# One more FFN row tile per block moved from plain to Winograd products, with GpSimd forming the first weight sums and the weight slots remapped

A Trainium2 kernel in raw Bass, reviewed for correctness before it was run.

## The reference

~~~python
import math
import jax, jax.numpy as jnp
from jax import lax
import numpy as np
D_MODEL = 1024
BATCH = 1
SEQ = 512
DEPTH = 1
DEC_BATCH = 8
DEC_SEQ = 16
PAST_LEN = 1024
CHUNK = 64
GM_CHUNK = 128
GM_HEADS = 8
GM_HEAD_DIM = 128
GM_WIDTH = GM_HEADS * GM_HEAD_DIM
SSD_HEADS = 16
SSD_HEAD_DIM = 64
SSD_WIDTH = SSD_HEADS * SSD_HEAD_DIM
SSD_GROUPS = 2
SSD_STATE = 128
CONV_W = 4
CONV_DIM = SSD_WIDTH + 2 * SSD_GROUPS * SSD_STATE
D_MIX = GM_WIDTH + SSD_WIDTH
D_IN_PROJ = 2 * GM_WIDTH + SSD_WIDTH + CONV_DIM + SSD_HEADS
D_FF = 2816
N_MOD = 9
EPS = 1e-6
kernel_name = "hymba_gmlp_ssd_macaron_adaln_stream"
def rmsnorm(x, g):
    xf = x.astype(jnp.float32)
    y = xf * lax.rsqrt(jnp.mean(xf * xf, axis=-1, keepdims=True) + EPS)
    return (y * g.astype(jnp.float32)).astype(x.dtype)
def modulate(h, shift, scale):
    return h * (1 + scale[:, None, :]) + shift[:, None, :]
def swiglu(h, w1, w2):
    g, u = jnp.split(h @ w1, 2, axis=-1)
    return (jax.nn.silu(g) * u) @ w2
def chunk_gmlp(u, v, norm_g, ws, bias):
    bsz, t_len, _ = u.shape
    L = min(GM_CHUNK, t_len)
    nc = t_len // L
    u = jax.nn.gelu(u)
    vf = jax.nn.gelu(v).astype(jnp.float32).reshape(bsz, t_len, GM_HEADS, GM_HEAD_DIM)
    mu = jnp.mean(vf, axis=-1, keepdims=True)
    vc = vf - mu
    var = jnp.mean(vc * vc, axis=-1, keepdims=True)
    vn = (vc * lax.rsqrt(var + EPS)).reshape(bsz, t_len, GM_WIDTH)
    vn = (vn * norm_g.astype(jnp.float32)).astype(u.dtype)
    mask = jnp.tril(jnp.ones((L, L), dtype=bool))
    wm = jnp.where(mask, ws[:, :L, :L], 0.0)
    vb = vn.reshape(bsz, nc, L, GM_HEADS, GM_HEAD_DIM)
    mixed = jnp.einsum('hts,bcshd->bcthd', wm, vb) + bias[:, :L].T[:, :, None]
    return u * mixed.reshape(bsz, t_len, GM_WIDTH), vn
def causal_conv(xbc, buf, w, b):
    t_len = xbc.shape[1]
    xp = jnp.concatenate([buf.astype(xbc.dtype), xbc], axis=1)
    y = sum(xp[:, k:k + t_len] * w[k] for k in range(CONV_W)) + b
    return jax.nn.silu(y), xp[:, t_len:]
def ssd_scan(x, dt, a, bm, cm, h0):
    f32 = jnp.float32
    bsz, t_len = x.shape[:2]
    L = min(CHUNK, t_len)
    nc = t_len // L
    hg = SSD_HEADS // SSD_GROUPS
    xr = x.astype(f32).reshape(bsz, nc, L, SSD_GROUPS, hg, SSD_HEAD_DIM)
    dtr = dt.astype(f32).reshape(bsz, nc, L, SSD_GROUPS, hg)
    br = bm.astype(f32).reshape(bsz, nc, L, SSD_GROUPS, SSD_STATE)
    cr = cm.astype(f32).reshape(bsz, nc, L, SSD_GROUPS, SSD_STATE)
    a_cum = jnp.cumsum(dtr * a.astype(f32).reshape(SSD_GROUPS, hg), axis=2)
    xdt = xr * dtr[..., None]
    ac = jnp.transpose(a_cum, (0, 1, 3, 4, 2))
    mask = jnp.tril(jnp.ones((L, L), dtype=bool))
    seg = ac[..., :, None] - ac[..., None, :]
    decay = jnp.exp(jnp.where(mask, seg, -jnp.inf))
    cb = jnp.einsum('bclgn,bcsgn->bcgls', cr, br)
    y_diag = jnp.einsum('bcgls,bcghls,bcsghp->bclghp', cb, decay, xdt)
    decay_states = jnp.exp(a_cum[:, :, -1:] - a_cum)
    states = jnp.einsum('bcsgn,bcsgh,bcsghp->bcghpn', br, decay_states, xdt)
    chunk_decay = jnp.exp(a_cum[:, :, -1])
    h0r = h0.astype(f32).reshape(bsz, SSD_GROUPS, hg, SSD_HEAD_DIM, SSD_STATE)
    def step(h, inp):
        st, dec = inp
        return dec[..., None, None] * h + st, h
    h_final, h_prev = lax.scan(step, h0r, (jnp.swapaxes(states, 0, 1), jnp.swapaxes(chunk_decay, 0, 1)))
    h_prev = jnp.swapaxes(h_prev, 0, 1)
    y_off = jnp.einsum('bclgn,bclgh,bcghpn->bclghp', cr, jnp.exp(a_cum), h_prev)
    y = (y_diag + y_off).reshape(bsz, t_len, SSD_HEADS, SSD_HEAD_DIM)
    return y, h_final.reshape(bsz, SSD_HEADS, SSD_HEAD_DIM, SSD_STATE)
def hybrid_mixer(h, ssm0, conv0, w_in, gm_norm_g, gm_ws, gm_b, conv_w, conv_b,
                 dt_bias, a_log, d_skip, ssd_norm_g, w_out):
    f32 = jnp.float32
    bsz, t_len, _ = h.shape
    proj = h @ w_in
    s1 = GM_WIDTH
    s2 = 2 * GM_WIDTH
    s3 = s2 + SSD_WIDTH
    s4 = s3 + CONV_DIM
    u, v, z, xbc, dt_raw = jnp.split(proj, [s1, s2, s3, s4], axis=-1)
    gm_out, gm_v = chunk_gmlp(u, v, gm_norm_g, gm_ws, gm_b)
    xbc_c, conv_new = causal_conv(xbc, conv0, conv_w, conv_b)
    xs, bm, cm = jnp.split(xbc_c, [SSD_WIDTH, SSD_WIDTH + SSD_GROUPS * SSD_STATE], axis=-1)
    xs = xs.reshape(bsz, t_len, SSD_HEADS, SSD_HEAD_DIM)
    dt = jax.nn.softplus(dt_raw.astype(f32) + dt_bias.astype(f32))
    a = -jnp.exp(a_log.astype(f32))
    y, ssm_new = ssd_scan(xs, dt, a,
                          bm.reshape(bsz, t_len, SSD_GROUPS, SSD_STATE),
                          cm.reshape(bsz, t_len, SSD_GROUPS, SSD_STATE), ssm0)
    y = y + d_skip.astype(f32)[:, None] * xs.astype(f32)
    y = y.reshape(bsz, t_len, SSD_WIDTH) * jax.nn.silu(z.astype(f32))
    y = rmsnorm(y, ssd_norm_g).astype(h.dtype)
    out = jnp.concatenate([gm_out, y], axis=-1) @ w_out
    return out, ssm_new.astype(ssm0.dtype), conv_new, gm_v
def run_trunk(x, c, ssm_init, conv_init, keep_v, w_ada, b_ada, norm_g, ffn_w1, ffn_w2, w_in,
              gm_norm_g, gm_ws, gm_b, conv_w, conv_b, dt_bias, a_log, d_skip, ssd_norm_g,
              w_out, final_norm_g, w_ada_final, b_ada_final):
    sc = jax.nn.silu(c)
    ssm_out, conv_out, v_out = [], [], []
    for l in range(DEPTH):
        mod = sc @ w_ada[l] + b_ada[l]
        sh1, sc1, g1, sh2, sc2, g2, sh3, sc3, g3 = jnp.split(mod, N_MOD, axis=-1)
        hn = modulate(rmsnorm(x, norm_g[l, 0]), sh1, sc1)
        x = x + 0.5 * g1[:, None, :] * swiglu(hn, ffn_w1[l, 0], ffn_w2[l, 0])
        hn = modulate(rmsnorm(x, norm_g[l, 1]), sh2, sc2)
        m, ssm_l, conv_l, v_l = hybrid_mixer(hn, ssm_init[l], conv_init[l], w_in[l], gm_norm_g[l],
                                             gm_ws[l], gm_b[l], conv_w[l], conv_b[l], dt_bias[l],
                                             a_log[l], d_skip[l], ssd_norm_g[l], w_out[l])
        x = x + g2[:, None, :] * m
        hn = modulate(rmsnorm(x, norm_g[l, 2]), sh3, sc3)
        x = x + 0.5 * g3[:, None, :] * swiglu(hn, ffn_w1[l, 1], ffn_w2[l, 1])
        ssm_out.append(ssm_l)
        conv_out.append(conv_l)
        if keep_v:
            v_out.append(v_l)
    shf, scf = jnp.split(sc @ w_ada_final + b_ada_final, 2, axis=-1)
    y = modulate(rmsnorm(x, final_norm_g), shf, scf)
    v_stack = jnp.stack(v_out) if keep_v else None
    return y, jnp.stack(ssm_out), jnp.stack(conv_out), v_stack
def setup_inputs(seed: int = 0) -> dict:
    key = jax.random.key(seed)
    ks = jax.random.split(key, 25)
    f32 = jnp.float32
    def nrm(k, shape, s):
        return jax.random.normal(k, shape, f32) * s
    dt0 = jnp.exp(jax.random.uniform(ks[17], (DEPTH, SSD_HEADS), f32, math.log(1e-3), math.log(1e-1)))
    return {
        "x_prompt": nrm(ks[0], (BATCH, SEQ, D_MODEL), 1.0),
        "x_sample": nrm(ks[1], (DEC_BATCH, DEC_SEQ, D_MODEL), 1.0),
        "state_ssm": nrm(ks[2], (DEPTH, DEC_BATCH, SSD_HEADS, SSD_HEAD_DIM, SSD_STATE), 0.1),
        "state_conv": nrm(ks[3], (DEPTH, DEC_BATCH, CONV_W - 1, CONV_DIM), 0.5),
        "c_prompt": nrm(ks[4], (BATCH, D_MODEL), 1.0),
        "c_sample": nrm(ks[5], (DEC_BATCH, D_MODEL), 1.0),
        "w_ada": nrm(ks[6], (DEPTH, D_MODEL, N_MOD * D_MODEL), 0.5 * D_MODEL ** -0.5),
        "b_ada": nrm(ks[7], (DEPTH, N_MOD * D_MODEL), 0.02),
        "norm_g": 1.0 + nrm(ks[8], (DEPTH, 3, D_MODEL), 0.02),
        "ffn_w1": nrm(ks[9], (DEPTH, 2, D_MODEL, 2 * D_FF), D_MODEL ** -0.5),
        "ffn_w2": nrm(ks[10], (DEPTH, 2, D_FF, D_MODEL), D_FF ** -0.5),
        "w_in": nrm(ks[11], (DEPTH, D_MODEL, D_IN_PROJ), D_MODEL ** -0.5),
        "gm_norm_g": 1.0 + nrm(ks[12], (DEPTH, GM_WIDTH), 0.02),
        "gm_ws": nrm(ks[13], (DEPTH, GM_HEADS, GM_CHUNK, GM_CHUNK), GM_CHUNK ** -0.5),
        "gm_b": 1.0 + nrm(ks[14], (DEPTH, GM_HEADS, GM_CHUNK), 0.02),
        "conv_w": nrm(ks[15], (DEPTH, CONV_W, CONV_DIM), CONV_W ** -0.5),
        "conv_b": nrm(ks[16], (DEPTH, CONV_DIM), 0.02),
        "dt_bias": dt0 + jnp.log(-jnp.expm1(-dt0)),
        "a_log": jnp.log(jax.random.uniform(ks[18], (DEPTH, SSD_HEADS), f32, 1.0, 16.0)),
        "d_skip": 1.0 + nrm(ks[19], (DEPTH, SSD_HEADS), 0.1),
        "ssd_norm_g": 1.0 + nrm(ks[20], (DEPTH, SSD_WIDTH), 0.02),
        "w_out": nrm(ks[21], (DEPTH, D_MIX, D_MODEL), D_MIX ** -0.5),
        "final_norm_g": 1.0 + nrm(ks[22], (D_MODEL,), 0.02),
        "w_ada_final": nrm(ks[23], (D_MODEL, 2 * D_MODEL), 0.5 * D_MODEL ** -0.5),
        "b_ada_final": nrm(ks[24], (2 * D_MODEL,), 0.02),
    }
def reference(x_prompt, x_sample, state_ssm, state_conv, c_prompt, c_sample, w_ada, b_ada, norm_g,
              ffn_w1, ffn_w2, w_in, gm_norm_g, gm_ws, gm_b, conv_w, conv_b, dt_bias, a_log, d_skip,
              ssd_norm_g, w_out, final_norm_g, w_ada_final, b_ada_final):
    params = (w_ada, b_ada, norm_g, ffn_w1, ffn_w2, w_in, gm_norm_g, gm_ws, gm_b, conv_w, conv_b,
              dt_bias, a_log, d_skip, ssd_norm_g, w_out, final_norm_g, w_ada_final, b_ada_final)
    bp = x_prompt.shape[0]
    ssm0 = jnp.zeros((DEPTH, bp, SSD_HEADS, SSD_HEAD_DIM, SSD_STATE), state_ssm.dtype)
    conv0 = jnp.zeros((DEPTH, bp, CONV_W - 1, CONV_DIM), state_conv.dtype)
    y_prompt, ssm_prompt, conv_prompt, _ = run_trunk(x_prompt, c_prompt, ssm0, conv0, False, *params)
    y_sample, ssm_sample, conv_sample, gm_v_sample = run_trunk(x_sample, c_sample, state_ssm, state_conv,
                                                               True, *params)
    return (y_prompt, y_sample, ssm_prompt, conv_prompt, ssm_sample, conv_sample, gm_v_sample)
_drawn_inputs = setup_inputs
def setup_inputs(seed=0):
    import zlib
    import numpy as np
    out = dict(_drawn_inputs(seed))
    spreads = {}
    factors = {'gm_norm_g': 8.398,
     'gm_b': 46.035,
     'd_skip': 5.295,
     'ssd_norm_g': 32.939,
     'final_norm_g': 2.875,
     'b_ada_final': 2.833}
    for name, (base, spread) in spreads.items():
        noise = np.random.default_rng([zlib.crc32(name.encode()), seed]).standard_normal(out[name].shape)
        drawn = base * np.exp(spread * noise) if base else spread * noise
        out[name] = __import__('jax').numpy.asarray(drawn.astype(out[name].dtype))
    for name, factor in factors.items():
        out[name] = (out[name] * factor).astype(out[name].dtype)
    return out
~~~

## The kernel before

This version passed the check below.

Parts that the change does not touch are left out, as marked.

~~~python
from contextlib import ExitStack
import concourse.bass as bass
from concourse import mybir
F32 = mybir.dt.float32
F32R = mybir.dt.float32r
ACT = mybir.ActivationFunctionType
ALU = mybir.AluOpType
AX = mybir.AxisListType
P = 128
D_MODEL = 1024
SEQ = 512
DEC_BATCH = 8
DEC_SEQ = 16
TOK = SEQ + DEC_BATCH * DEC_SEQ
HALF = TOK // 2
BANK = 512
TT = TOK // P
ST = TT - 1
KD = D_MODEL // P
NSTR = 1 + DEC_BATCH
GRP = TOK // DEC_SEQ
D_FF = 2816
FF_TILES = D_FF // P
PARTS = (4, 4, 4, 4, 3, 3)
PART0 = (0, 4, 8, 12, 16, 19)
PLAIN = 3
KQ = KD // 2
WB = KQ * P
SLOTS = 7
HEADS = 16
HDIM = 64
NSTATE = 128
SSD_G = 2
QUAD = 32
HG = HEADS // SSD_G
CONV_W = 4
CONV_DIM = D_MODEL + 2 * SSD_G * NSTATE
CT = CONV_DIM // P
DT_AT = CT - 2
XT_ = D_MODEL // P
D_IN = 4 * D_MODEL + 2 * SSD_G * NSTATE + HEADS
COL_U, COL_V, COL_Z, COL_X = 0, D_MODEL, 2 * D_MODEL, 3 * D_MODEL
COL_DT = D_IN - QUAD
N_MOD = 9
MODT = (N_MOD + 2) * KD
EPS = 1e-6
HP = HEADS * HDIM // P
PAD_P = SEQ + CONV_W - 1
PAD_S = DEC_SEQ + CONV_W - 1
PAD = PAD_P + DEC_BATCH * PAD_S
CONV_N = PAD - (CONV_W - 1)
TAIL = NSTR * (CONV_W - 1)
R_NORM, R_FINAL, R_SSDN, R_CW, R_CB = 0, 24, 32, 40, 40 + CONV_W * CT
N_PAR = R_CB + CT
MIX_AT = 4
H0_RING = 4
DECAY_ACT = 2
YO_AT, WITHIN_AT = 6, 5
STATE_KEEP = 4
Y_LAG = 3
PAIR = 2 * DEC_SEQ
ADA_COLS = 2 * P
ADA_FIRST = 2 * D_MODEL // ADA_COLS
FIRST_CHUNK = (0, 4, 2, 6, 1, 5, 3, 7)
FIRST_RAW = (2, 3, 4, 0, 1, 2, 3, 4)
FIRST_TILE = (0, 1, 4, 5, 2, 3, 6, 7)
FIRST_ROWS = {0: (0, 1), 1: (2, 3), 2: (4,), 3: (5,), 4: (6, 7)}
FIRST_COLS = {0: (0, 1), 1: (2, 3), 3: (4, 5), 4: (6, 7)}
ADA_MAIN = N_MOD * D_MODEL // ADA_COLS
ADA_ALL = (N_MOD + 2) * D_MODEL // ADA_COLS
DUOS = (ADA_ALL - ADA_FIRST) // 2
DUO_GAP = (12, 14)
def trunk_program(nc, x_prompt, x_sample, state_ssm, state_conv, c_prompt, c_sample, w_ada, b_ada, norm_g,
# ... lines 74 to 77 left out
    def sb(name, shape, dt=F32, stack=None):
        return (stack or top).enter_context(nc.sbuf_tensor(name, shape, dt))
    def ps(name, cols):
        return top.enter_context(nc.psum_tensor(name, [P, cols], F32))
    def sem(name):
        return top.enter_context(nc.semaphore(name))
# ... lines 84 to 86 left out
    wbuf = ExitStack()
    raw = [sb("raw0", [P, 4 * WB], stack=wbuf)]
    slots = [sb(f"slot{i}", [P, 2 * WB], F32R, wbuf) for i in range(4)]
    wbuf.close()
    wraw = [sb(f"wraw{i}", [P, KD * P]) for i in range(2)]
# ... lines 92 to 202 left out
    U_X = 0
    U_Z = U_X + CT
    U_V = U_Z + KD
    U_OG = U_V + 2 * KD
    U_OY = U_OG + KD
    U_END = U_OY + KD
# ... lines 209 to 293 left out
    HALF_ROWS = [(h, c) for h in range(2) for c in range(ST)] + [(h, ST) for h in range(2)]
    z_bank_of = lambda f: pC if f == KD - 1 else pB
    R_TURNS = 8
# ... lines 297 to 307 left out
    CBLK = DEC_BATCH * PAIR
# ... lines 309 to 353 left out
    wada = w_ada[0].rearrange("(k p) n -> p k n", p=P)
    wadaf = w_ada_final.rearrange("(k p) n -> p k n", p=P)
    ws_t = gm_ws[0].rearrange("h t s -> t h s")
    h0_d = state_ssm[0].rearrange("b (j h) p n -> j (h p) b n", h=2)
    h1_d = ssm_sample[0].rearrange("b (j h) p n -> j (h p) b n", h=2)
    hp_d = ssm_prompt[0, 0].rearrange("(j h) p n -> (h p) j n", h=2)
    N_PAIR = FF_TILES
    PART_OF = [part for part, kh in enumerate(PARTS) for _ in range(kh)]
    BLK_PAIR, BLK_DOWN, JOB_PAIR, JOB_DOWN, JOB_END = [], [], [], [], []
    for part, kh in enumerate(PARTS):
        for _ in range(kh):
            BLK_PAIR.append(JOB_END[-1] if JOB_END else 0)
            JOB_PAIR.append(len(JOB_END))
            JOB_END.append(BLK_PAIR[-1] + (4 if len(BLK_PAIR) <= PLAIN else SLOTS))
        BLK_DOWN.append(JOB_END[-1])
        JOB_DOWN.append(len(JOB_END))
        JOB_END += [BLK_DOWN[-1] + KQ, BLK_DOWN[-1] + KD]
    NB, JOBS = JOB_END[-1], len(JOB_END)
    SLOT0, RAW0 = (2, 4), (0, 1)
    BLOCK = {}
    for p, b in enumerate(BLK_PAIR):
        for j in range(4 if p < PLAIN else SLOTS):
            BLOCK[b + j] = ("plain" if p < PLAIN else "wino", p, j)
    for part, b in enumerate(BLK_DOWN):
        for d in range(KD):
            BLOCK[b + d] = ("down", part, d)
    DUO_ROWS = ({1: 0, 2: 1, 5: 2, 7: 3, 9: 4, 11: 5, 13: 6, 15: 7, 16: 8, 18: 9, 19: 10, 21: 11}, {3: 16, 7: 17})
    def job_of(b):
        kind, p, j = BLOCK[b]
        return JOB_PAIR[p] if kind != "down" else JOB_DOWN[p] + j // KQ
    def raw_of(fi, r):
        return (r + RAW0[fi]) % 2
    def raw_count(fi, r):
        n = 0
        for s in range(fi + 1):
            for q in range(JOBS if s < fi else r + 1):
                if raw_of(s, q) == raw_of(fi, r):
                    n += 16 if q in JOB_DOWN or q - 1 in JOB_DOWN else 32
        return n
    def slot_of(fi, b, lo, cols):
        return slots[(b + SLOT0[fi]) % SLOTS][:, lo * WB:lo * WB + cols]
    def source_of(fi, b):
        kind, p, j = BLOCK[b]
        w = raw[raw_of(fi, job_of(b))]
        if kind == "down":
            c = j % KQ
            return w[:, 0:PARTS[p] * WB].rearrange("p (k n) -> p k n", n=WB)[:, :, c * P:(c + 1) * P]
        if kind == "plain":
            c = (0, 2, 1, 3)[j] if p == 0 else j
            return w[:, c * WB:(c + 1) * WB]
        return (w[:, 0:WB], w[:, 2 * WB:3 * WB], s2w[:, :], w[:, 3 * WB:4 * WB], s1w[:, :], w[:, WB:2 * WB],
                w[:, 0:WB])[j]
    def slot_as(fi, b, lo):
        kind, p, j = BLOCK[b]
        if kind != "down":
            return slot_of(fi, b, lo, WB)
        return slot_of(fi, b, lo, PARTS[p] * P).rearrange("p (k n) -> p k n", n=P)
    S_AT = {1: 2, 2: 3, 4: 1, 6: 4}
    def wino_before(fi, p):
        return fi * (N_PAIR - PLAIN) + p - PLAIN
    def third_beside(fi, part):
        return fi == 1 and PARTS[part] == KQ - 1
    LOWS_BESIDE = ((0,), (), (), (1,), (2,), (3,), (4,), (5, 6, 7))
    def down_halves(fi, part, d):
        if d == 2 and third_beside(fi, part):
            p = PART0[part] + PARTS[part] - 1
            return x_bank[(p + 1) % 2], x_bank[p % 2]
        a = acc[(d + int(d < 2 or not third_beside(fi, part))) % 2]
        return half(a, 0), half(a, 1)
    def lane_of(duo):
# ... lines 424 to 458 left out
    def after_first(i):
        return not isinstance(i, int) or i > 0
    def evacuated(eng, n, i=0):
        eng.wait_ge(acc_free[n % 2], i + (n // 2 + 1))
    def all_evacuated(eng, p, n):
        eng.wait_ge(acc_free[p], (n + 1 - p) // 2)
    LAST_SQUARE = {1: 0, 3: 1, 4: 2}
    ADDED0 = (0, 0, KD - 1, 2 * KD - 1, 3 * KD - 2)
    def wait(eng, s, v):
        if not isinstance(v, int) or v > 0:
            eng.wait_ge(s, v)
    block = top.enter_context(nc.Block())
    @block.sync
    def _(sp):
# ... lines 473 to 491 left out
        def load_job(fi, r):
# ... lines 493 to 503 left out
            h0, kh, c = PART0[part], PARTS[part], (r - JOB_DOWN[part]) * WB
            sp.dma_start(kxn(w, kh, WB), w2[fi, :, h0:h0 + kh, c:c + WB]).then_inc(done, 16)
        def load_first_weights(odd):
            for d in range(2):
# ... lines 508 to 544 left out
        load_job(0, 1)
        sp.wait_ge(ch_mm, ADA_FIRST)
        load_duo(0)
        for q, src in enumerate((dt_bias, a_log, d_skip)):
# ... lines 549 to 589 left out
        for i in range(KD // 2):
            load_two(U_OY, wout[:, KD:2 * KD, :], 0)(i)
            if i == 0:
                sp.wait_ge(unit_done, U_OY)
                load_job(1, 0)
            if i == 1:
                sp.wait_ge(unit_done, U_OY + 1)
            if i:
                load_duo(DUO_GAP[1] + int(i == 3), ((0,), (1,), range(2))[i - 1])
        sp.wait_ge(wlo_done, U_END)
        load_job(1, 1)
        load_ffn(1, 2, {2: DUO_GAP[1] + 2, JOB_PAIR[5] + 2: DUO_GAP[1] + 3})
# ... lines 602 to 607 left out
        sp.wait_ge(y_out, 16 * len(HALF_ROWS))
    @block.gpsimd
    def _(pool):
        st = Steps(pool, pool_step)
        def select(t, pattern, mult, base):
            st.done(nc.gpsimd.affine_select(out=t, in_=t, pattern=pattern, compare_op=ALU.is_ge, fill=0.0,
                                            base=base, channel_multiplier=mult))
        st.done(nc.gpsimd.memset(ident[:, :], 0.0))
        st.done(nc.gpsimd.affine_select(out=ident[:, :], in_=ident[:, :], pattern=[[-1, P]],
                                        compare_op=ALU.not_equal, fill=1.0, base=0, channel_multiplier=1))
        nc.gpsimd.memset(ones[:, :], 1.0)
        nc.gpsimd.memset(c_f32[:, :, :], 0.0)
        nc.gpsimd.memset(ones_mean[:, :], 1.0 / D_MODEL)
        nc.gpsimd.memset(upto[:, :, :], 1.0)
        nc.gpsimd.memset(after[:, :, :], 1.0)
        st.done(nc.gpsimd.memset(stream_of[:, :], 1.0))
        select(upto[:, :, :], [[0, 2], [1, P]], -1, 0)
        select(after[:, :, :], [[0, 2], [-1, P]], 1, -1)
# ... lines 626 to 630 left out
        select(stream_of[:, :], [[DEC_SEQ, DEC_BATCH]], -1, DEC_SEQ - 1)
        nc.gpsimd.memset(eps_t[:, :], EPS).then_inc(masks_done, 1)
        def first_product(j):
            f = FIRST_TILE[j]
            st.done(nc.gpsimd.tensor_tensor(out=hn_f(f)[:, SEQ:TOK], in0=xT[:, f * TOK + SEQ:(f + 1) * TOK],
                                            in1=rT[:, SEQ:TOK], op=ALU.mult))
        def norm_samples(m, used0, shift, scale):
            wait(pool, rms_mm, m)
            if m != 4:
                nc.gpsimd.memset(ssum[:, :], 0.0).then_inc(ssum_zero, 1)
            if m == 0:
                pool.wait_ge(xt_done, TT)
                pool.wait_ge(rs_ready, 1)
                first_product(0)
                first_product(1)
            else:
                pool.wait_ge(mod_ready, (0, 5, 5, 5, 6)[m])
            for j in range(KD):
                f = FIRST_TILE[j] if m == 0 else j if used0 else j // 2 + KQ * (j % 2)
                t = tms[f % 2][:, :] if used0 else hn_f(f)[:, SEQ:TOK]
                if used0 and f >= 2:
                    if m == 1:
                        pool.wait_ge(tms_ready, KD + f - 1)
                    else:
                        used0(f - 2)
# ... lines 656 to 658 left out
                if m == 0:
                    pool.wait_ge(mod_ready, j // 2 + 1)
                    st.done(nc.gpsimd.tensor_tensor(out=tv, in0=tv, in1=per_stream[0], op=ALU.mult))
                    nc.gpsimd.tensor_tensor(out=tv, in0=tv, in1=per_stream[1], op=ALU.add).then_inc(tms_ready, 1)
                    if j + 2 < KD:
                        first_product(j + 2)
                    continue
                if m == 3 and j:
                    pool.wait_ge(prod_ready, 2 * KD + j + 1)
                    st.done(nc.gpsimd.tensor_tensor(out=tv, in0=tv, in1=per_stream[0], op=ALU.mult))
                    nc.gpsimd.tensor_tensor(out=tv, in0=tv, in1=per_stream[1], op=ALU.add).then_inc(tms_ready, 1)
                    continue
                st.done(nc.gpsimd.tensor_tensor(out=tv, in0=by_stream(xT[:, f * TOK + SEQ:(f + 1) * TOK]),
                                                in1=per_stream[0], op=ALU.mult))
                if f == 0:
                    pool.wait_ge(rs_ready, m + 1)
                st.done(nc.gpsimd.tensor_tensor(out=t, in0=t, in1=rT[:, SEQ:TOK], op=ALU.mult))
                to = tv
                if m == 1:
                    to = by_stream(tmp[f % 2][:, SEQ:TOK])
                    if f >= 2:
                        used0(f - 2)
                nc.gpsimd.tensor_tensor(out=to, in0=tv, in1=per_stream[1], op=ALU.add).then_inc(tms_ready, 1)
        norm_samples(0, None, 0, KD)
        pool.wait_ge(blk_done, BLK_DOWN[-1])
        pool.dma_start(st_row, state_conv[0].rearrange("b k c -> (b k) c")).then_inc(st_in, 16)
        norm_samples(1, lambda f: pool.wait_ge(hn_ready, KD + f + 1), 3 * KD, 4 * KD)
        pool.wait_ge(st_tr, 3)
        for i in range(2):
            nc.gpsimd.memset(xpad[i][:, 0:CONV_W - 1], 0.0).then_inc(pad0_ready, 1)
        pool.wait_ge(tail_done, 1)
        pool.dma_start(conv_prompt[0, 0], tail_row[0:CONV_W - 1, :]).then_inc(tail_out, 16)
        pool.dma_start(conv_sample[0].rearrange("b k c -> (b k) c"), tail_row[CONV_W - 1:TAIL, :]).then_inc(tail_out, 16)
        for q in range(2):
            pool.wait_ge(hout_ready, q + 1)
            pool.dma_start(hp_d[:, q * HP // 2:(q + 1) * HP // 2, :], hout[q].rearrange("p (j n) -> p j n", n=NSTATE)
                           ).then_inc(hout_out, 16)
        for j in range(HP):
            pool.wait_ge(h1_ready, j + 1)
            pool.dma_start(h1_d[j], h0_ring[j % len(h0_ring)][:, :, :]).then_inc(h1_out[j % len(h0_ring)], 16)
        def v_store(i):
            pool.wait_ge(vn_ready, i + 1)
            pool.dma_start(gm_v_sample[0].rearrange("b t d -> (b t) d")[:, bass.ds(i * P, P)],
                           xadd[:, ST * P:TT * P]).then_inc(v_out, 16)
        repeat(pool, None, 0, 0, KD, v_store)
        pool.wait_ge(v_out, 16 * KD)
        norm_samples(3, None, 6 * KD, 7 * KD)
        pool.wait_ge(mod_ready, 6)
        nc.gpsimd.tensor_copy(sh_wide.rearrange("p (f b t) -> p f b t", f=KD, b=DEC_BATCH),
                              modc[:, 9 * KD:10 * KD, 1:NSTR].unsqueeze(3).broadcast_to([P, KD, DEC_BATCH, DEC_SEQ])
                              ).then_inc(tms_ready, 1)
        def z_samples(f):
            pool.wait_ge(x_ready, 2 * KD + f + 1)
            wait(pool, z_tr, f - 1)
            nc.gpsimd.tensor_tensor(out=by_stream(tmp[f % 2][:, SEQ:TOK]),
                                    in0=by_stream(xT[:, f * TOK + SEQ:(f + 1) * TOK]),
                                    in1=modc[:, 10 * KD + f, 1:NSTR].unsqueeze(2).broadcast_to(
                                        [P, DEC_BATCH, DEC_SEQ]), op=ALU.mult).then_inc(tms_ready, 1)
        for f in range(KD):
            z_samples(f)
    @block.tensor
    def _(pe):
        mm = nc.tensor.matmul
        def unit(n, i, hi, lo, k_ready, ks=None):
            p, kt = n % 2, KD
            wh, wl = (kxn(weights(n, i, t, kt * P), kt, P) for t in range(2))
# ... lines 725 to 735 left out
            if ks[-1] == kt - 1:
                last.then_inc(unit_done, 1)
        def unit_by_halves(n, i, hi, lo, k_ready):
            p, kt = n % 2, KD
# ... lines 740 to 742 left out
            for h in range(2):
# ... lines 744 to 749 left out
                if h == 0:
                    last.then_inc(half_done, 1)
            last.then_inc(unit_done, 1)
        def dt_rows(k):
            for t, a in enumerate((hn_hi, hn_lo)):
# ... lines 755 to 768 left out
        def mean_square(m):
            out = pC
            j = LAST_SQUARE.get(m)
            pe.wait_ge(sq_added, ADDED0[m] + KD - (j is not None) - (m == 4))
            for c in range(TT):
                last = mm(out[:, c * P:(c + 1) * P], ssum[:, c * P:(c + 1) * P], ones_mean[:, 0:1].broadcast_to([P, P]),
                          start=(c in (0, ST)), stop=(j is None and c >= ST - 1))
            if m == 4:
                pe.wait_ge(sq_ready, m * KD - 1)
                for c in range(TT):
                    mm(out[:, c * P:(c + 1) * P], rT[:, c * P:(c + 1) * P], ones_mean[:, 0:1].broadcast_to([P, P]),
                       start=False, stop=False)
            if j is not None:
                for c in range(TT):
                    if c == 0:
# ... lines 784 to 824 left out
        def duo_rows(duo):
            for j in range(2):
                pe.wait_ge(*duo_in(duo, j))
            if duo == 0:
                pe.wait_ge(ch_sum, ADA_FIRST)
            elif not lane_of(duo):
                pe.wait_ge(d_row, duo)
# ... lines 832 to 838 left out
        def duo_cols(duo):
# ... lines 840 to 846 left out
            last.then_inc(d_tr, 1)
        def cond_rows(bank, raw):
            for k in range(KD):
                q = k % (P // QUAD)
# ... lines 851 to 853 left out
        def chunk_cols(i, m, bank, row):
            pe.wait_ge(ch_row, i + (m + 1))
            for f in range(2):
                last = mm(ch_cols[bank][:, f * NSTR:(f + 1) * NSTR], row[:, f * P:(f + 1) * P], quadsum[:, 0:NSTR],
                          start=True, stop=True)
            last.then_inc(ch_tr, 1)
        def first_rows(s):
            wait(pe, ch_row, s - 1)
# ... lines 862 to 948 left out
        def first_downs(fi, part):
# ... lines 950 to 952 left out
            for stretch in range(2):
                for d in range(3 if third else 2):
# ... lines 955 to 959 left out
                    if 0 in ks:
# ... lines 961 to 963 left out
                        elif d == 1:
                            pe.wait_ge(c_sum, 3 * (wino_before(fi, PART0[part] + kt - 1) + 1))
                    elif d == 0:
                        pe.wait_ge(hid_ready, fi * N_PAIR + PART0[part] + kt)
# ... lines 968 to 977 left out
        TURNS = {3: {12: 0}, 4: {12: 1}, 5: {6: 2}, 6: {0: 3, 12: 4}, 7: {9: 5}}
# ... lines 979 to 995 left out
        def down(fi, part, d):
# ... lines 997 to 999 left out
            if d == 1:
                pe.wait_ge(c_sum, 3 * (wino_before(fi, PART0[part] + kt - 1) + 1))
            else:
                wait(pe, down_used, before + max(d - 1 - int(third_beside(fi, part) and d < 5), 0))
# ... lines 1004 to 1128 left out
        LAST_P = ST * SSD_G - 1
# ... lines 1130 to 1310 left out
    def _(act):
        st = Steps(act, act_step)
        A = nc.scalar.activation
        def hi(n, i=0):
# ... lines 1315 to 1320 left out
            if not isinstance(i, int) or n + 2 * i not in (U_X + 2, U_OG + 2):
                wait(act, unit_done, i * 2 + (n - 1))
            A(weights(n, i, 0, w), wraw[p][:, 0:w], ACT.Copy).then_inc(whi_done, 1)
        def done(n, i=0):
            act.wait_ge(unit_done, i * 2 + (n + 1))
        def blk(fi, b):
            if b >= NB:
                return
            kind, p, j = BLOCK[b]
            if kind == "wino" and j in S_AT:
                act.wait_ge(s_sum, 4 * wino_before(fi, p) + S_AT[j])
            elif fi == 0 and kind == "plain" and p == 0:
                act.wait_ge(first_in[j // 2], 32)
            else:
                act.wait_ge(raw_in[raw_of(fi, job_of(b))], raw_count(fi, job_of(b)))
            if b >= SLOTS:
                act.wait_ge(blk_done, fi * NB + b - SLOTS + 1)
            elif fi:
                act.wait_ge(unit_done, U_OY if b < 3 else U_END)
            A(slot_as(fi, b, 0), source_of(fi, b), ACT.Copy).then_inc(blk_hi, 1)
        def rms_root(m):
# ... lines 1342 to 1384 left out
        def norm_first():
            def row(s):
                act.wait_ge(ch_mm, s + 1)
                wait(act, ch_tr, s - 1)
                A(ada_row[s % 2][:, :], ch_rows[s % 2], ACT.Copy).then_inc(ch_row, 1)
            row(0)
# ... lines 1391 to 1448 left out
        def duo_row(duo):
            lane = lane_of(duo)
            act.wait_ge(d_mm, duo + 1 + int(duo in DUO_GAP))
            if not lane:
                wait(act, d_tr, duo)
            A(srow[:, lane * ADA_COLS:(lane + 1) * ADA_COLS], q_rows[lane], ACT.Copy).then_inc(d_row, 1)
        def t_high(fi, kk):
            act.wait_ge(t_sum, 3 * (KQ * fi + kk + 1))
            A(t_part(0, kk, 0, 1), t2_f(kk), ACT.Copy)
            A(t_part(0, kk, 1, 3), t34_f(kk)[:, :], ACT.Copy).then_inc(thi_ready, 1)
        def t1_high(fi):
            act.wait_ge(blk_done, fi * NB + BLK_PAIR[PLAIN])
            for q in range(2):
                A(hn_hi[:, 2 * q * TOK:2 * (q + 1) * TOK].rearrange("p (k x) -> p k x", k=2)[:, :, HALF:TOK],
                  t1_two(q), ACT.Copy).then_inc(thi_ready, 1)
        def hid_high(fi, p):
            act.wait_ge(hidp_done, fi * N_PAIR + p + 1)
            A(tile(hid_hi, p - PART0[PART_OF[p]]), hidp[:, :], ACT.Copy).then_inc(hhi_ready, 1)
        def plain_pair(fi, p):
            b = BLK_PAIR[p]
            if p == 1:
                t_high(fi, 1)
            act.wait_ge(blk_done, fi * NB + b + 2)
            A(split2(silg[:, :]), halves(acc[0]), ACT.Silu).then_inc(silu_done, 1)
            if p == 0:
                t_high(fi, 0)
            if p == 1:
                t_high(fi, 2)
            if p == 2:
                t_high(fi, 3)
            blk(fi, b + 7)
            blk(fi, b + 8)
            act.wait_ge(blk_done, fi * NB + b + 4)
            if p == PLAIN - 1:
                t1_high(fi)
            hid_high(fi, p)
            blk(fi, b + 9)
            blk(fi, b + 10)
        def wino_pair(fi, p):
            b, n = BLK_PAIR[p], wino_before(fi, p)
            x = x_bank[p % 2]
            def snapshot(name, bank, done):
                act.wait_ge(blk_done, fi * NB + b + done)
                A(snaps[name], bank, ACT.Copy).then_inc(snap, 1)
            snapshot("s0", x, 1)
            blk(fi, b + 7)
            snapshot("p7", z_bank, 2)
            blk(fi, b + 8)
            snapshot("s1", x, 3)
            blk(fi, b + 9)
            blk(fi, b + 10)
            snapshot("s2", x, 5)
            blk(fi, b + 11)
            blk(fi, b + 12)
            act.wait_ge(c_sum, 3 * (n + 1))
# ... lines 1504 to 1508 left out
        def ffn(fi, squares):
            last_part = len(PARTS) - 1
            for part, kh in enumerate(PARTS):
                for p in range(PART0[part], PART0[part] + kh):
                    if p < PLAIN:
                        plain_pair(fi, p)
                    else:
# ... lines 1516 to 1544 left out
        norm_first()
        for b in range(4, SLOTS):
            blk(0, b)
        ffn(0, 0)
# ... lines 1549 to 1744 left out
        for q in range(2):
            duo_row(DUO_GAP[1] + q)
        for b in range(4, SLOTS):
            blk(1, b)
        ffn(1, ADDED0[4])
# ... lines 1750 to 1753 left out
    def _(dve):
        V = nc.vector
        st = Steps(dve, dve_step)
        def lo(n, i=0):
            if isinstance(i, int) and n + 2 * i >= U_END:
                return
            p, w = n % 2, KD * P
            dve.wait_ge(whi_done, i * 2 + (n + 1))
            V.tensor_tensor(out=weights(n, i, 1, w), in0=wraw[p][:, 0:w], in1=weights(n, i, 0, w).bitcast(F32),
                            op=ALU.subtract).then_inc(wlo_done, 1)
        def done(n, i=0):
            dve.wait_ge(unit_done, i * 2 + (n + 1))
        def add_gated(n, i, f, q, count_x):
            done(n, i)
# ... lines 1768 to 1783 left out
            g = gate[:, q, (f + 1) * GRP - DEC_BATCH:(f + 1) * GRP].unsqueeze(2).broadcast_to([P, DEC_BATCH, DEC_SEQ])
            V.tensor_tensor(out=by_stream(xadd[:, SEQ:TOK]), in0=by_stream(a[1][:, SEQ - HALF:HALF]), in1=g,
                            op=ALU.mult)
        def add_samples(x):
            return V.tensor_tensor(out=x[:, SEQ:TOK], in0=x[:, SEQ:TOK], in1=xadd[:, SEQ:TOK], op=ALU.add)
        def add_gated_by_halves(m, a, q, finished, used, after_first_half):
            x = tile(xT, KD - 1)
            dve.wait_ge(half_done, LAST_SQUARE[m] + 1)
            gated_prompt(x, a, q, KD - 1, 0, HALF).then_inc(xhalf_ready, 1)
            after_first_half()
            dve.wait_ge(*finished)
            gated_samples(a, q, KD - 1)
            gated_prompt(x, a, q, KD - 1, HALF, SEQ).then_inc(used[0], 1)
            dve.wait_ge(*used)
            add_samples(x).then_inc(x_ready, 1)
        def s_add(out, in0, in1, op):
            V.tensor_tensor(out=out, in0=in0, in1=in1, op=op).then_inc(s_sum, 1)
        def first_sums(fi, b):
            if b not in BLOCK or BLOCK[b][0] != "wino" or BLOCK[b][2] or (fi, b) in summed:
                return
            summed.add((fi, b))
            w = raw[raw_of(fi, job_of(b))]
            a11, a21, a22 = w[:, 0:WB], w[:, 2 * WB:3 * WB], w[:, 3 * WB:4 * WB]
            dve.wait_ge(raw_in[raw_of(fi, job_of(b))], raw_count(fi, job_of(b)))
            n = wino_before(fi, BLOCK[b][1])
            if n:
                dve.wait_ge(blk_lo, last_low[4])
            s_add(s1w[:, :], a21, a22, ALU.add)
            dve.wait_ge(s_sum, 4 * n + 1)
            s_add(a21, a11, a21, ALU.subtract)
        summed, last_low = set(), {}
        def blk(fi, b):
            if b >= NB:
                return
            kind, p, j = BLOCK[b]
            w = raw[raw_of(fi, job_of(b))]
            if kind == "wino":
                n = wino_before(fi, p)
                first_sums(fi, b)
                if j == 1:
                    if n:
                        dve.wait_ge(blk_lo, last_low[2])
                    dve.wait_ge(s_sum, 4 * n + 2)
                    s_add(s2w[:, :], s1w[:, :], w[:, 0:WB], ALU.subtract)
                if j == 3:
                    dve.wait_ge(s_sum, 4 * n + 3)
                    dve.wait_ge(blk_lo, fi * NB + b - 2)
                    s_add(w[:, 0:WB], w[:, WB:2 * WB], s2w[:, :], ALU.subtract)
            dve.wait_ge(blk_hi, fi * NB + b + 1)
            V.tensor_tensor(out=slot_as(fi, b, 1), in0=source_of(fi, b), in1=slot_as(fi, b, 0).bitcast(F32),
                            op=ALU.subtract).then_inc(blk_lo, 1)
            if kind == "wino":
                last_low[j] = fi * NB + b + 1
        def add_square(k, square=sq):
            dve.wait_ge(sq_ready, k + 1)
            V.tensor_tensor(out=ssum[:, :], in0=ssum[:, :], in1=square[:, :], op=ALU.add).then_inc(sq_added, 1)
        def r_of(m):
            dve.wait_ge(rms_sqrt, m + 1)
# ... lines 1842 to 1845 left out
        def low(j, f):
            dve.wait_ge(nhi_ready, nhi0[0] + j + 1)
            V.tensor_tensor(out=tile(hn_lo, f), in0=hn_f(f), in1=tile(hn_hi, f).bitcast(F32), op=ALU.subtract
                            ).then_inc(hn_ready, 1)
        def norm_first():
# ... lines 1851 to 1879 left out
        def norm(m, shift, scale):
# ... lines 1881 to 1886 left out
            for f in range(KD):
# ... lines 1888 to 1894 left out
                V.scalar_tensor_tensor(out=tile(hn_lo, f), in0=tmp[f % 2][:, :], scalar=modc[:, shift + f, 0:1],
                                       in1=tile(hn_hi, f).bitcast(F32), op0=ALU.add, op1=ALU.subtract
                                       ).then_inc(hn_ready, 1)
            nhi0[0] += KD
# ... lines 1899 to 1911 left out
        def duo_sum(duo):
            dve.wait_ge(d_tr, duo + 1 + int(duo in DUO_GAP))
            base = 2 * ADA_FIRST + 4 * duo
            out = modc[:, base:base + 4, :].rearrange("p (j t) c -> p j t c", t=2)
            part = q_cols[lane_of(duo)].rearrange("p (t j h c) -> p h j t c", t=2, j=2, c=QUAD)[:, :, :, :, 0:NSTR]
# ... lines 1917 to 1919 left out
        def first_scale(q):
            for s in (2 * q, 2 * q + 1):
                dve.wait_ge(ch_tr, s + 1)
                m = 2 * FIRST_CHUNK[s]
                V.tensor_tensor(out=modc[:, m:m + 2, :], in0=ch_cols[s % 2].rearrange("p (f c) -> p f c", c=NSTR),
# ... lines 1925 to 1935 left out
        def spread_gate(q, factor):
# ... lines 1937 to 1941 left out
            st.done(V.tensor_scalar(out=g[:, :, GRP - DEC_BATCH:GRP], in0=v[:, :, 1:NSTR],
                                    scalar1=factor, scalar2=None, op0=ALU.mult))
        def t_sums(fi, kk):
            a, b, n = hn_f(kk), hn_f(kk + KQ), 3 * (KQ * fi + kk)
            V.tensor_tensor(out=t1_f(kk), in0=half_of(a, 1), in1=half_of(a, 0), op=ALU.subtract).then_inc(t_sum, 1)
            V.tensor_tensor(out=half_of(t34_f(kk), 0), in0=half_of(b, 1), in1=half_of(a, 1), op=ALU.subtract)
            dve.wait_ge(t_sum, n + 1)
            V.tensor_tensor(out=t2_f(kk), in0=half_of(b, 1), in1=t1_f(kk), op=ALU.subtract).then_inc(t_sum, 1)
            dve.wait_ge(t_sum, n + 2)
            V.tensor_tensor(out=half_of(t34_f(kk), 1), in0=half_of(b, 0), in1=t2_f(kk), op=ALU.subtract
                            ).then_inc(t_sum, 1)
        def t_low(fi, kk):
            dve.wait_ge(thi_ready, 6 * fi + kk + 1)
            V.tensor_tensor(out=t_part(1, kk, 0, 1), in0=t2_f(kk), in1=t_part(0, kk, 0, 1).bitcast(F32),
                            op=ALU.subtract)
            V.tensor_tensor(out=t_part(1, kk, 1, 3), in0=t34_f(kk)[:, :], in1=t_part(0, kk, 1, 3).bitcast(F32),
                            op=ALU.subtract).then_inc(t_ready, 1)
        def t1_low(fi):
            for q in range(2):
                dve.wait_ge(thi_ready, 6 * fi + KQ + q + 1)
                dst, high = (t[:, 2 * q * TOK:2 * (q + 1) * TOK].rearrange("p (k x) -> p k x", k=2)[:, :, HALF:TOK]
                             for t in (hn_lo, hn_hi))
                V.tensor_tensor(out=dst, in0=t1_two(q), in1=high.bitcast(F32), op=ALU.subtract).then_inc(t_ready, 1)
        def hid_low(fi, p):
            dve.wait_ge(hhi_ready, fi * N_PAIR + p + 1)
            i = p - PART0[PART_OF[p]]
            V.tensor_tensor(out=tile(hid_lo, i), in0=hidp[:, :], in1=tile(hid_hi, i).bitcast(F32), op=ALU.subtract
                            ).then_inc(hid_ready, 1)
        def plain_pair(fi, p, cols):
            b = BLK_PAIR[p]
            if p == 0:
                t_sums(fi, 0)
            if p == 1:
                t_sums(fi, 1)
                t_low(fi, 1)
                t_sums(fi, 2)
            if p == 2:
                t_sums(fi, 3)
                t_low(fi, 3)
                blk(fi, b + 7)
                blk(fi, b + 8)
            dve.wait_ge(blk_done, fi * NB + b + 4)
            dve.wait_ge(silu_done, fi * N_PAIR + p + 1)
            V.tensor_tensor(out=split2(hidp[:, :]), in0=split2(silg[:, :]), in1=halves(acc[1]), op=ALU.mult
                            ).then_inc(hidp_done, 1)
            if cols is not None:
                duo_sum(cols)
            if p < PLAIN - 1:
                t_low(fi, (0, 2)[p])
                blk(fi, b + 7)
                blk(fi, b + 8)
            else:
                t1_low(fi)
            hid_low(fi, p)
            blk(fi, b + 9)
            blk(fi, b + 10)
        def wino_pair(fi, p, cols):
            b, n = BLK_PAIR[p], wino_before(fi, p)
            blk(fi, b + 7)
            blk(fi, b + 8)
            if cols is not None:
                duo_sum(cols)
            blk(fi, b + 9)
            dve.wait_ge(blk_done, fi * NB + b + 4)
            dve.wait_ge(snap, 4 * n + 3)
            dve.wait_ge(hid_ready, fi * N_PAIR + p)
            V.tensor_tensor(out=c21, in0=snaps["s1"], in1=z_bank, op=ALU.add).then_inc(c_sum, 1)
            blk(fi, b + 10)
            dve.wait_ge(snap, 4 * n + 4)
            V.tensor_tensor(out=c22, in0=snaps["s2"], in1=snaps["p7"], op=ALU.add).then_inc(c_sum, 1)
            blk(fi, b + 11)
            dve.wait_ge(blk_done, fi * NB + b + 6)
# ... lines 2014 to 2020 left out
            blk(fi, b + 13)
            hid_low(fi, p)
        def down(fi, part, d, q, between):
            b, last = fi * NB + BLK_DOWN[part] + d, part == len(PARTS) - 1
# ... lines 2025 to 2042 left out
        def ffn(fi, q, sq0):
            cols = None
            for part, kh in enumerate(PARTS):
                for p in range(PART0[part], PART0[part] + kh):
                    if p < PLAIN:
                        plain_pair(fi, p, cols)
                    else:
# ... lines 2050 to 2099 left out
        V.tensor_tensor(out=dtw[:, :, QUAD:2 * QUAD], in0=dtw_raw[:, :, :],
                        in1=dtw[:, :, 0:QUAD].bitcast(F32), op=ALU.subtract).then_inc(dtw_ready, 1)
        norm(1, 3 * KD, 4 * KD)
        lo(U_X + 2)
# ... lines 2104 to 2197 left out
        dve.wait_ge(dta_hi, 1)
        V.tensor_tensor(out=dt_er[:, :], in0=dt_a[:, :], in1=dt_z, op=ALU.subtract).then_inc(dta_lo, 1)
        make_wd(0)
        dve.wait_ge(cb_done, 1)
# ... lines 2202 to 2232 left out
        def make_cblk(g):
            C = bcf[:, SSD_G + g, SEQ:TOK].rearrange("p (q t) -> p q t", t=PAIR)
# ... lines 2235 to 2411 left out
_INPUTS = ("x_prompt", "x_sample", "state_ssm", "state_conv", "c_prompt", "c_sample", "w_ada", "b_ada", "norm_g",
           "ffn_w1", "ffn_w2", "w_in", "gm_norm_g", "gm_ws", "gm_b", "conv_w", "conv_b", "dt_bias", "a_log",
           "d_skip", "ssd_norm_g", "w_out", "final_norm_g", "w_ada_final", "b_ada_final")
_OUTPUTS = (("y_prompt", (1, SEQ, D_MODEL)), ("y_sample", (DEC_BATCH, DEC_SEQ, D_MODEL)),
# ... lines 2416 to 2419 left out
def kernel(**inputs):
# ... lines 2421 to 2425 left out
    for name in _INPUTS:
        a = np.ascontiguousarray(inputs[name])
        arrays[f"in_{name}"] = a
        args.append(nc.dram_tensor(f"in_{name}", a.shape, mybir.dt.from_np(a.dtype), kind="ExternalInput").ap())
    for name, shape in _OUTPUTS:
        args.append(nc.dram_tensor(f"out_{name}", shape, F32, kind="ExternalOutput").ap())
# ... lines 2432 to 2435 left out
~~~

## The change

The change cuts the plain gate/up pairs at the head of each FFN from three to two, so one more pair runs as seven half-size products instead of four full blocks. The token sums T1 to T4 are therefore made almost entirely during pair 0, two tiles deep. The weight sums of the first Winograd pair go to the idle GpSimd engine so that they do not lengthen the Vector engine's work. The slot map of the first FFN becomes a table, because the block count per FFN grows from 193 to 196.

~~~diff
--- before.py
+++ after.py
@@ -22,9 +22,9 @@
 D_FF = 2816
 FF_TILES = D_FF // P
 PARTS = (4, 4, 4, 4, 3, 3)
 PART0 = (0, 4, 8, 12, 16, 19)
-PLAIN = 3
+PLAIN = 2
 KQ = KD // 2
 WB = KQ * P
 SLOTS = 7
 HEADS = 16
@@ -368,9 +368,9 @@
         BLK_DOWN.append(JOB_END[-1])
         JOB_DOWN.append(len(JOB_END))
         JOB_END += [BLK_DOWN[-1] + KQ, BLK_DOWN[-1] + KD]
     NB, JOBS = JOB_END[-1], len(JOB_END)
-    SLOT0, RAW0 = (2, 4), (0, 1)
+    SLOT_OF, RAW0 = ((0, 1, 2, 3, 6, 4, 5), (4, 5, 6, 0, 1, 2, 3)), (0, 1)
     BLOCK = {}
     for p, b in enumerate(BLK_PAIR):
         for j in range(4 if p < PLAIN else SLOTS):
             BLOCK[b + j] = ("plain" if p < PLAIN else "wino", p, j)
@@ -390,9 +390,9 @@
                 if raw_of(s, q) == raw_of(fi, r):
                     n += 16 if q in JOB_DOWN or q - 1 in JOB_DOWN else 32
         return n
     def slot_of(fi, b, lo, cols):
-        return slots[(b + SLOT0[fi]) % SLOTS][:, lo * WB:lo * WB + cols]
+        return slots[SLOT_OF[fi][b % SLOTS]][:, lo * WB:lo * WB + cols]
     def source_of(fi, b):
         kind, p, j = BLOCK[b]
         w = raw[raw_of(fi, job_of(b))]
         if kind == "down":
@@ -678,9 +678,25 @@
                     to = by_stream(tmp[f % 2][:, SEQ:TOK])
                     if f >= 2:
                         used0(f - 2)
                 nc.gpsimd.tensor_tensor(out=to, in0=tv, in1=per_stream[1], op=ALU.add).then_inc(tms_ready, 1)
+        def s_sum_first(out, in0, in1, op):
+            nc.gpsimd.tensor_tensor(out=out, in0=in0, in1=in1, op=op).then_inc(s_sum, 1)
+        def weight_sums(fi):
+            r, n = JOB_PAIR[PLAIN], wino_before(fi, PLAIN)
+            w = raw[raw_of(fi, r)]
+            a11, a21, a22 = w[:, 0:WB], w[:, 2 * WB:3 * WB], w[:, 3 * WB:4 * WB]
+            if fi:
+                pool.wait_ge(unit_done, U_END)
+            else:
+                pool.wait_ge(ch_tr, ADA_FIRST)
+            pool.wait_ge(raw_in[raw_of(fi, r)], raw_count(fi, r))
+            s_sum_first(s1w[:, :], a21, a22, ALU.add)
+            pool.wait_ge(s_sum, 4 * n + 1)
+            s_sum_first(a21, a11, a21, ALU.subtract)
+            s_sum_first(s2w[:, :], s1w[:, :], a11, ALU.subtract)
         norm_samples(0, None, 0, KD)
+        weight_sums(0)
         pool.wait_ge(blk_done, BLK_DOWN[-1])
         pool.dma_start(st_row, state_conv[0].rearrange("b k c -> (b k) c")).then_inc(st_in, 16)
         norm_samples(1, lambda f: pool.wait_ge(hn_ready, KD + f + 1), 3 * KD, 4 * KD)
         pool.wait_ge(st_tr, 3)
@@ -702,8 +718,9 @@
                            xadd[:, ST * P:TT * P]).then_inc(v_out, 16)
         repeat(pool, None, 0, 0, KD, v_store)
         pool.wait_ge(v_out, 16 * KD)
         norm_samples(3, None, 6 * KD, 7 * KD)
+        weight_sums(1)
         pool.wait_ge(mod_ready, 6)
         nc.gpsimd.tensor_copy(sh_wide.rearrange("p (f b t) -> p f b t", f=KD, b=DEC_BATCH),
                               modc[:, 9 * KD:10 * KD, 1:NSTR].unsqueeze(3).broadcast_to([P, KD, DEC_BATCH, DEC_SEQ])
                               ).then_inc(tms_ready, 1)
@@ -1465,24 +1482,24 @@
             act.wait_ge(hidp_done, fi * N_PAIR + p + 1)
             A(tile(hid_hi, p - PART0[PART_OF[p]]), hidp[:, :], ACT.Copy).then_inc(hhi_ready, 1)
         def plain_pair(fi, p):
             b = BLK_PAIR[p]
-            if p == 1:
-                t_high(fi, 1)
             act.wait_ge(blk_done, fi * NB + b + 2)
             A(split2(silg[:, :]), halves(acc[0]), ACT.Silu).then_inc(silu_done, 1)
             if p == 0:
                 t_high(fi, 0)
-            if p == 1:
-                t_high(fi, 2)
-            if p == 2:
-                t_high(fi, 3)
+                t_high(fi, 1)
             blk(fi, b + 7)
-            blk(fi, b + 8)
+            if p:
+                blk(fi, b + 8)
             act.wait_ge(blk_done, fi * NB + b + 4)
-            if p == PLAIN - 1:
+            if p:
                 t1_high(fi)
             hid_high(fi, p)
+            if p == 0:
+                t_high(fi, 2)
+                blk(fi, b + 8)
+                t_high(fi, 3)
             blk(fi, b + 9)
             blk(fi, b + 10)
         def wino_pair(fi, p):
             b, n = BLK_PAIR[p], wino_before(fi, p)
@@ -1798,9 +1815,9 @@
             add_samples(x).then_inc(x_ready, 1)
         def s_add(out, in0, in1, op):
             V.tensor_tensor(out=out, in0=in0, in1=in1, op=op).then_inc(s_sum, 1)
         def first_sums(fi, b):
-            if b not in BLOCK or BLOCK[b][0] != "wino" or BLOCK[b][2] or (fi, b) in summed:
+            if b not in BLOCK or BLOCK[b][0] != "wino" or BLOCK[b][2] or BLOCK[b][1] == PLAIN or (fi, b) in summed:
                 return
             summed.add((fi, b))
             w = raw[raw_of(fi, job_of(b))]
             a11, a21, a22 = w[:, 0:WB], w[:, 2 * WB:3 * WB], w[:, 3 * WB:4 * WB]
@@ -1819,9 +1836,9 @@
             w = raw[raw_of(fi, job_of(b))]
             if kind == "wino":
                 n = wino_before(fi, p)
                 first_sums(fi, b)
-                if j == 1:
+                if j == 1 and p > PLAIN:
                     if n:
                         dve.wait_ge(blk_lo, last_low[2])
                     dve.wait_ge(s_sum, 4 * n + 2)
                     s_add(s2w[:, :], s1w[:, :], w[:, 0:WB], ALU.subtract)
@@ -1970,30 +1987,31 @@
         def plain_pair(fi, p, cols):
             b = BLK_PAIR[p]
             if p == 0:
                 t_sums(fi, 0)
-            if p == 1:
                 t_sums(fi, 1)
-                t_low(fi, 1)
-                t_sums(fi, 2)
-            if p == 2:
-                t_sums(fi, 3)
-                t_low(fi, 3)
+            else:
                 blk(fi, b + 7)
                 blk(fi, b + 8)
             dve.wait_ge(blk_done, fi * NB + b + 4)
             dve.wait_ge(silu_done, fi * N_PAIR + p + 1)
             V.tensor_tensor(out=split2(hidp[:, :]), in0=split2(silg[:, :]), in1=halves(acc[1]), op=ALU.mult
                             ).then_inc(hidp_done, 1)
             if cols is not None:
                 duo_sum(cols)
-            if p < PLAIN - 1:
-                t_low(fi, (0, 2)[p])
+            if p == 0:
+                t_low(fi, 0)
+                t_sums(fi, 2)
+                t_low(fi, 1)
                 blk(fi, b + 7)
+                t_sums(fi, 3)
+                hid_low(fi, p)
+                t_low(fi, 2)
                 blk(fi, b + 8)
+                t_low(fi, 3)
             else:
                 t1_low(fi)
-            hid_low(fi, p)
+                hid_low(fi, p)
             blk(fi, b + 9)
             blk(fi, b + 10)
         def wino_pair(fi, p, cols):
             b, n = BLK_PAIR[p], wino_before(fi, p)
~~~

## The check

The check is the build for the chip, then a run in the instruction-level simulator with its race detector on. The run must end, and the outputs must be finite and agree with the reference within bounds. The ways it can end:

A. it passes
B. a data race: two accesses to the same memory (SBUF, PSUM or DRAM) that nothing orders, a PSUM bank conflict among them
C. a semaphore race: a wait that different increments can meet, or an increment or clear that is not ordered with a wait and can change what the wait sees
D. deadlock or hang: instructions wait on each other for ever, whether the build finds the cycle, the simulator stops, or the run times out
E. NaN or inf turns up in an output or on the way
F. wrong values: finite, but they differ from the reference by more than the check allows
G. a read of memory that was never written or still holds another tile's data, or an access out of bounds
H. the build refuses the kernel: no space, an operand or instruction that the hardware rules do not allow, or a check of the builder such as low-precision accumulation
I. the chip stops the program with an error

## The review, before the run

**Block counts.** Pairs 0 and 1 hold blocks 0-7, pair 2 holds 8-14, pair 3 holds 15-21, and the downs of part 0 start at 22. `NB` is 8 + 20·7 + 48 = 196. ScalarE makes 7, 8, 9, 10 in pair 0 and 11 to 14 in pair 1. Vector makes the same sets, so no block is skipped or made twice. Job numbers and `raw_count` do not depend on `PLAIN`.

**`s_sum`, now with two writers.** GpSimd adds 4n+1, 4n+2 and 4n+3 for the first Winograd pair. Vector adds 4n+4 only after `dve.wait_ge(s_sum, 4 * n + 3)`. Pair 3 starts at 4(n+1)+1 behind that in Vector's order. The first FFN ends at 80, and `wino_before(1, 2)` is 20, so GpSimd's second wait is for 81. `first_sums` skips `p == PLAIN` and the `j == 1` sum requires `p > PLAIN`, so nothing is counted twice.

**Data of those sums.**
- `s2w` reads `s1w` behind the wait for 4n+1, which satisfies the GpSimd read-after-write rule.
- ScalarE reads the changed `a21` after 4n+2, `s2w` after 4n+3 and `s1w` after 4n+1. Vector follows through `blk_hi`.
- Vector overwrites `a11` after 4n+3 and after block 8's low part (`b - 2` = 9), so GpSimd's reads of `a11` are finished.
- Reloading `raw[0]` is ordered behind these reads through `s_sum`, the blocks and `blk_lo`.
- `s1w` and `s2w` are guarded by `ch_tr >= 8` in the first FFN and by `unit_done >= U_END` in the second.

**Token sums.** Vector's order is s0 s1, product, l0 s2 l1, block 7, s3, hid_low, l2, block 8, l3. ScalarE's order is h0 h1, block 7, hid_high, h2, block 8, h3. The counts 3, 6, 9, 12 of `t_sum` and 1 to 4 of `thi_ready` keep their old sequence. s2 follows l0 and s3 follows l1, so a two-deep `t34_f` is safe. A one-deep `t34_f`, or one that shares `hidp`, would not be, because s1 now precedes l0 and the product. Its argument `kk` and the depth-two order point to a ring of two.

T1 overwrites a quarter of `hn_hi` only after `blk_done >= BLK_PAIR[2]` = 8, when every plain product is done.

**Deadlock.**
- h2 needs s2, which needs l0, which needs h0: no cycle.
- s3 needs block 7's high part, which ScalarE issues before it waits for s3.
- l2 needs h2, which precedes ScalarE's block 8.
- Block 14 needs `s_sum` 4, made in Vector's block 11 at the start of pair 1. Block 11 needs ScalarE's block 11, which follows Silu behind `blk_done` 6.
- GpSimd needs job 2, which depends on the first four blocks and on nothing GpSimd does later.

**Slots.** Reuse stays periodic in 7, so `blk_done >= b - SLOTS + 1` still protects each slot. The second FFN keeps 4, 5, 6, 0, 1, 2, 3, which matches its `U_OY`/`U_END` split. At the end of the first FFN, slots 0-3 are last used at NB-7 to NB-4, one block earlier than before. Waits relative to `NB` for unit weights therefore stay valid. Slots 4 and 5 keep their place.

**Least trust.** Slots 0 and 1 now receive blocks 0 and 1 inside `norm_first`, where they used to receive blocks 5 and 6 afterwards. Slot 6 is now last read at NB-3 instead of NB-7. The buffers that share those bytes are not visible. Block 4 keeps slot 6, so that slot is still written after `norm_first`, which suggests the sharing was considered. A missed alias would most likely show as a data race.

**PSUM.** `x_bank[0]` is first used at pair 2 instead of pair 4. Plain pairs use `acc`, and earlier uses are behind Tensor's waits on the norm.

**Numerics.** Twenty of 22 pairs use Winograd instead of 19, with the same high/low split, so the added error is small.

Chances: A 64, B 16, C 3, D 6, E 1, F 5, G 2, H 3, I 0.

Forecast: A

## The result

The version failed with a data race.

~~~text
RaceCondition: Single-core race (core 0)
WRITE(xadd) without proper synchronization with prior op READ(xadd) which is DVE instruction #55, but this WRITE is only synchronized with DVE instructions through #51.
Prior Instruction I-13394 : DVE TensorTensor out=[dt.float32r@tT_set+1280:[[7680, 128], [1, 640]]] in=[dt.float32@xadd_set:[[640, 128], [1, 640]], dt.float32@tT_set+320:[[7680, 128], [1, 640]]] op=AluOpType.subtract  update:S[t_ready]++1
Current Instruction I-13396 : DVE TensorTensor out=[dt.float32@xadd_set:[[640, 128], [1, 320]]] in=[dt.float32@hnf_set+4800:[[7680, 128], [1, 320]], dt.float32@hnf_set+4160:[[7680, 128], [1, 320]]] op=AluOpType.subtract 
~~~

## The repair

A later version passed the same check. Against the failing version:

~~~diff
--- before.py
+++ after.py
@@ -1954,18 +1954,20 @@
             v = modc[:, (3 * q + 2) * KD:(3 * q + 3) * KD, :]
             g = gate[:, q, :].rearrange("p (f g) -> p f g", f=KD)
             V.tensor_scalar(out=g[:, :, 0:GRP - DEC_BATCH],
                             in0=v[:, :, 0:1].broadcast_to([P, KD, GRP - DEC_BATCH]),
                             scalar1=factor, scalar2=None, op0=ALU.mult)
             st.done(V.tensor_scalar(out=g[:, :, GRP - DEC_BATCH:GRP], in0=v[:, :, 1:NSTR],
                                     scalar1=factor, scalar2=None, op0=ALU.mult))
         def t_sums(fi, kk):
             a, b, n = hn_f(kk), hn_f(kk + KQ), 3 * (KQ * fi + kk)
+            if kk >= 2:
+                dve.wait_ge(t_ready, 6 * fi + kk - 1)
             V.tensor_tensor(out=t1_f(kk), in0=half_of(a, 1), in1=half_of(a, 0), op=ALU.subtract).then_inc(t_sum, 1)
             V.tensor_tensor(out=half_of(t34_f(kk), 0), in0=half_of(b, 1), in1=half_of(a, 1), op=ALU.subtract)
             dve.wait_ge(t_sum, n + 1)
             V.tensor_tensor(out=t2_f(kk), in0=half_of(b, 1), in1=t1_f(kk), op=ALU.subtract).then_inc(t_sum, 1)
             dve.wait_ge(t_sum, n + 2)
             V.tensor_tensor(out=half_of(t34_f(kk), 1), in0=half_of(b, 0), in1=t2_f(kk), op=ALU.subtract
                             ).then_inc(t_sum, 1)
         def t_low(fi, kk):
             dve.wait_ge(thi_ready, 6 * fi + kk + 1)
~~~

## Why

**The two instructions.** The prior one ends with `update:S[t_ready]++1`, reads 640 columns of `xadd` and subtracts a slice of `tT`. That is the second instruction of `t_low`, with `in0=t34_f(kk)[:, :]`. Its offsets +320 and +1280 fit tile `kk` = 0, if each tile takes 1920 columns (7680 / 4), the high part first and the low part 960 columns on.

The current one writes the first 320 columns of `xadd` from two `hnf` slices. Both slices start 320 columns into a 640-wide tile. That is the second instruction of `t_sums`: `half_of(t34_f(kk), 0)`, made from `half_of(b, 1)` and `half_of(a, 1)`. So `t34_f` is a ring, and one of its buffers is `xadd`. Tiles 0 and 2 share that buffer.

**The order after the change.** In pair 0 the Vector code now runs `t_sums(fi, 0)`, `t_sums(fi, 1)`, the `hidp` product, `t_low(fi, 0)`, `t_sums(fi, 2)`. The numbers I-13394 and I-13396 leave one instruction between them, the `t1_f` write of `t_sums(fi, 2)`, and no wait stands there. The read of `xadd` and the write over it are ordered only by their place in Vector's queue.

**The arithmetic.** Let the second instruction of `t_low(fi, 0)` be #55. Then:
- #54 is the first instruction of `t_low(fi, 0)`;
- #53 is the product (`cols` starts as `None`, so there is no `duo_sum`);
- #52 is the last instruction of `t_sums(fi, 1)`;
- #51 is that call's `t2_f` write, which raises `t_sum`.

`dve.wait_ge(t_sum, n + 2)` covers #51. The later wait on `thi_ready` covers less, because ScalarE reached it behind `t_sum` 3, from `t_sums(fi, 0)`. This is the tool's "only synchronized with DVE instructions through #51".

**Why the old version passed.** `t_low(fi, 0)` came in pair 0. In pair 1, `t_sums(fi, 1)` and `t_low(fi, 1)` stood before `t_sums(fi, 2)`. The waits on `t_sum` inside `t_sums(fi, 1)` are met by Vector instructions later than `t_low(fi, 0)`, so they also covered its read. Moving `t_sums(fi, 1)` ahead of `t_low(fi, 0)` took that cover away.

**The second place.** Tile 3 has the same hole. After `t_low(fi, 1)` come `blk(fi, b + 7)` and `t_sums(fi, 3)`. The block waits on `blk_hi`, which ScalarE raises without waiting for `t_low(fi, 1)`. No run shows this, since the tool stopped at the first report.

**The repair.** For `kk >= 2`, `dve.wait_ge(t_ready, 6 * fi + kk - 1)` stands at the head of `t_sums`. `t_ready` gains six per FFN, four from `t_low` and two from `t1_low`. The wait is for 6·fi + 1 at tile 2, which is `t_low(fi, 0)`, and 6·fi + 2 at tile 3, which is `t_low(fi, 1)`. Both are the last readers of the buffer about to be written. Both precede the wait on the same engine, so it cannot deadlock. The wait is a true completion order, so it cures the hazard as the checker defines it.

These two lines are the whole difference from the failing version, and that later version passed. The slot table, the GpSimd weight sums, the `s_sum` counts and `PLAIN = 2` itself therefore needed no correction.

**Not settled.** The definitions of `t34_f`, `hn_f` and `t_part` are left out. The message does not say which FFN ran. #55 is a low number and suggests the first, and both FFNs run the same code.

## On a chip

Harm on a chip is not shown. The Trainium skill's "VectorE: DVE Perf Modes" says the next Vector op waits until the pipe has emptied, but adds that an op that is not held starts earlier, and by its model ops whose SBUF operands all start in the same quadrant, as here, are not held. A further Vector instruction does lie between the read and the overwrite. That page measures stale data for a read after a write on one engine, and reports that one intervening instruction removes it. It measures no write after a read of this kind, so nothing shown proves the order safe.

## The review in hindsight

The review went wrong at "s2 follows l0 and s3 follows l1, so a two-deep `t34_f` is safe." It inferred the ring of two correctly and found the very pair that shares a buffer. It then took program order on Vector as the ordering, and no wait was named for either pair.

The printed code gave reason to doubt this. `t_sums` waits on its own increments between instructions of the same engine, as in `dve.wait_ge(t_sum, n + 1)`, for a read after a write. For a write after a read, `first_sums` waits on Vector's own `blk_lo`, in `dve.wait_ge(blk_lo, last_low[4])`, before it overwrites `s1w`. The review also credited GpSimd's `s1w` wait for a same-engine hazard, but did not ask for its like on Vector.

Listing the waits between `t_low(fi, 0)` and the second instruction of `t_sums(fi, 2)` gives none. The same list for the old order includes the `t_sum` waits of `t_sums(fi, 1)`, which the change moved to the front.

"The counts ... keep their old sequence" is true, but values that still match do not show which earlier instructions each wait covers. The least trust went to the slot map, which the repaired version keeps unchanged.

## What to carry to other kernels

When calls on one engine are reordered, list for each reused buffer the last reader, the next writer and the wait between them; program order on the Vector engine did not satisfy this check here. A wait placed for one hazard may be what covers another, so moving a call past its neighbour can uncover a ring even though every count still matches. For a ring, check that the writer waits, directly or through another wait, for the completion of every reader one ring length back.
